# Two-layer hybrid block with attention, mLSTM, spatial gating and branch merging

A Trainium2 kernel in Tile, and a series of changes to it. Each change is traced through the code, then its result is given.

Each of two layers streams weight units through `take`, which loads the current unit and the next one. Every raw half is split into a high part `wh` on `act` and a remainder `wl` on `dve`, and products are summed in PSUM from high and low parts. The generator `dense` projects the normalised input `xT` unit by unit, while the generator `mixers` runs full attention, windowed attention and the mLSTM heads; `interleave` alternates their instructions and honours the `need` marks. Branch results and gates go to DRAM in `ydram` and `sgd`, `merge` reloads and combines them, and `finish` applies the output projection, the residual and the next layer's normalisation. Tiles come from pools with a fixed number of slots per tag, and the accesses to each tile order the engines.

## The inputs

The reference program's inputs, by name, type and shape:

~~~text
x: float32 [1, 512, 1024]
c: float32 [1, 1024]
ctx: float32 [1, 256, 1024]
c_ctx: float32 [1024]
w_mod: float32 [2, 1024, 3072]
b_mod: float32 [2, 3072]
g_pre: float32 [2, 1024]
g_post: float32 [2, 1024]
w_in: float32 [2, 1024, 10768]
a_q_norm: float32 [2, 64]
a_k_norm: float32 [2, 64]
w_sink: float32 [2, 8]
sg_ln_g: float32 [2, 512]
sg_ln_b: float32 [2, 512]
sg_w: float32 [2, 4, 128, 128]
sg_b: float32 [2, 4, 128]
m_conv: float32 [2, 3, 1536]
m_b_i: float32 [2, 2, 4]
m_b_f: float32 [2, 2, 4]
m_norm: float32 [2, 512]
w_branch: float32 [2, 4, 512, 1024]
w_out: float32 [2, 1024, 1024]
~~~

## The kernel

This version passes the check below. Parts that the changes do not touch are left out, as marked.

~~~python
from contextlib import ExitStack
import numpy as np
import concourse.bass as bass
import concourse.tile as tile
from concourse import mybir
from concourse._compat import with_exitstack
F32 = mybir.dt.float32
F32R = mybir.dt.float32r
AF = mybir.ActivationFunctionType
ALU = mybir.AluOpType
AX = mybir.AxisListType
PSUM = bass.MemoryType.PSUM
DRAM = bass.MemoryType.DRAM
D = 1024
KT = 8
XT = 4
NT = 6
NTOK = 768
SEQ = 512
EPS = 1e-6
NEG = -1.0e30
UW = 2176
# ... lines 23 to 45 left out
IN_UNITS = _in_units()
UNIT_POS = {n: i for i, n in enumerate([n for n in IN_UNITS if n != "a_kv"])}
MERGE0 = 6672
RATIO = (1.4, 1.4)
@with_exitstack
def tile_hybrid_block(ctx, tc, A, out):
    nc = tc.nc
    sy, act, dve, pool, pe = nc.sync, nc.scalar, nc.vector, nc.gpsimd, nc.tensor
    const = ctx.enter_context(tc.tile_pool(name="const", bufs=1))
    xtp = ctx.enter_context(tc.tile_pool(name="xt", bufs=1))
    wp = ctx.enter_context(tc.tile_pool(name="w", bufs=2))
    bigp = ctx.enter_context(tc.tile_pool(name="big", bufs=4))
    mp = ctx.enter_context(tc.tile_pool(name="m", bufs=8))
    vp = ctx.enter_context(tc.tile_pool(name="v", bufs=2))
    tp = ctx.enter_context(tc.tile_pool(name="t", bufs=2))
    yp = ctx.enter_context(tc.tile_pool(name="y", bufs=8))
    ps_s = ctx.enter_context(tc.tile_pool(name="ps_s", bufs=2, space=PSUM))
    ps_b = ctx.enter_context(tc.tile_pool(name="ps_b", bufs=1, space=PSUM))
    ps_d = ctx.enter_context(tc.tile_pool(name="ps_d", bufs=3, space=PSUM))
    dp = ctx.enter_context(tc.tile_pool(name="dram", bufs=1, space=DRAM))
    def S():
        return ps_s.tile([128, 1024], F32, tag="s", name="s")
    def B():
        return ps_b.tile([128, 512], F32, tag="b", name="b")
    def DB():
        return ps_d.tile([128, 512], F32, tag="d", name="d")
    def BIG(shape, dt=F32):
        return bigp.tile(shape, dt, tag="big", name="big")
    def M(n=768, dt=F32):
        return mp.tile([128, n], dt, tag="m", name="m")
    def V6(shape, dt=F32):
        return vp.tile(shape, dt, tag="v", name="v")
    def T1():
        return tp.tile([128, 256], F32, tag="t1", name="t1", bufs=5)
    def ST():
        return tp.tile([128, 512], F32, tag="st", name="st", bufs=3)
    def XS(p=128, n=256):
        return tp.tile([p, n], F32, tag="xs", name="xs", bufs=4)
    def YD(n):
        return yp.tile([128, n], F32, tag="yd", name="yd")
    def YX(n):
        return yp.tile([128, n], F32, tag="yx", name="yx", bufs=12)
    def G48(n=48):
        return yp.tile([128, n], F32, tag="g", name="g", bufs=3)
    def v3(ap, k):
        return ap.rearrange("p (k n) -> p k n", k=k)
    def bc(ap, shape):
        return ap.to_broadcast(shape)
    def rd(ap):
        return ap.bitcast(F32)
    def cload(name, shape, src):
        t = const.tile(shape, F32, tag=name, name=name)
        sy.dma_start(out=t, in_=src)
        return t
    ident = cload("ident", [128, 128], A["c_ident"])
    sel = cload("sel", [5, 2], A["c_sel"])
    mask = cload("mask", [128, 2, 128], A["c_mask"])
# ... lines 103 to 105 left out
    ones = const.tile([128, 128], F32, tag="ones", name="ones")
    dve.memset(ones, 1.0)
    mhalf = const.tile([128, 8], F32, tag="mhalf", name="mhalf")
    dve.memset(mhalf, -0.5)
    FIRST = ["a_kv", "a_q0"]
    FILL = ["a_q1", "g_v0", "g_v1", "g_u0", "g_u1", "w_kv", "w_q0", "w_q1", "m_o0", "m0", "m1", "m2",
            "gate0_0", "gate0_1", "m_o1", "m3", "m4", "m5",
            "gate1_0", "gate1_1", "gate2_0", "gate2_1", "gate3_0", "gate3_1"]
    BRANCHES = (0, 1, 3, 2)
    stream = [("mod", 0, i) for i in range(8)]
    for l in range(2):
        stream += [("in", l, n) for n in FIRST + FILL]
        for bi, b in enumerate(BRANCHES):
            for j in range(KT):
                stream.append(("br", l, b, j))
                if l == 0 and bi == 2:
                    stream.append(("mod", 1, j))
                if bi == 3 and j >= 4:
                    stream.append(("mod", l, j + 4))
        stream += [("out", l, i) for i in range(4)]
    def src_of(d):
        if d[0] == "mod":
            return A["w_mod"][d[1], d[2]], 2048
        if d[0] == "in":
            if d[2] == "a_kv":
                return A["w_akv"][d[1]], 2176
            return A["w_in"][d[1], UNIT_POS[d[2]]], 2048
        if d[0] == "br":
            return A["w_br"][d[1], d[2], d[3]], 1536
        return A["w_out"][d[1], d[2]], 2048
    ready = {}
    state = {"next": 0}
    def emit_load(i):
        src, n = src_of(stream[i])
        wh = wp.tile([128, UW], F32R, tag="wh", name="wh")
        wl = wp.tile([128, UW], F32R, tag="wl", name="wl")
        hn = n // 2
        for j in range(2):
            raw = wp.tile([128, UW // 2], F32, tag="wr", name="wr", bufs=3)
            sy.dma_start(out=raw[:, :hn], in_=src[:, j * hn:(j + 1) * hn])
            sl = slice(j * hn, (j + 1) * hn)
            act.copy(wh[:, sl], raw[:, :hn])
            dve.tensor_sub(wl[:, sl], raw[:, :hn], rd(wh[:, sl]))
        ready[i] = (wh, wl)
    def take(d):
        i = state["next"]
        assert stream[i] == d, (stream[i], d)
        state["next"] = i + 1
        for j in (i, i + 1):
            if j < len(stream) and j not in ready:
                emit_load(j)
        return ready[i]
    def mm(o, l, r, start, stop):
        pe.matmul(o, l, r, start=start, stop=stop)
    cT = const.tile([128, KT, 2], F32, tag="cT", name="cT")
    sy.dma_start(out=cT, in_=A["c_both"])
    cth = const.tile([128, KT, 2], F32, tag="cth", name="cth")
    act.activation(cth, cT, AF.Tanh, scale=0.5)
    dve.scalar_tensor_tensor(out=cT, in0=cth, scalar=1.0, in1=cT, op0=ALU.add, op1=ALU.mult)
    sT = const.tile([128, KT, 4], F32R, tag="sT", name="sT")
    act.copy(sT[:, :, 0:2], cT)
    dve.tensor_sub(sT[:, :, 2:4], cT, rd(sT[:, :, 0:2]))
    modc = {}
    gate_g = {}
    def mod_unit(l, i):
        wh, wl = take(("mod", l, i))
        wh, wl = v3(wh[:, :2048], 8), v3(wl[:, :2048], 8)
        ps = DB()
        for k in range(KT):
            mm(ps[:4, :256], sT[:, k, :], wh[:, k, :], k == 0, False)
            mm(ps[:4, :256], sT[:, k, :], wl[:, k, :], False, k == KT - 1)
        rows = T1()[:5, :]
        sy.dma_start(out=rows[4:5, :], in_=A["b_mod"][l, i:i + 1, :])
        act.mul(rows[:4, :], ps[:4, :256], 0.5)
        if i < 8:
            if i == 0:
                modc[l] = const.tile([128, KT, 4], F32, tag="modc", name="modc", bufs=2)
                gp = const.tile([128, KT], F32, tag="gpre", name="gpre", bufs=2)
                sy.dma_start(out=gp, in_=A["g_pre"][l])
                modc[l, "g"] = gp
            pc = DB()
            mm(pc[:, 0:2], rows[:, 0:128], sel[:, 0:2], True, True)
            mm(pc[:, 2:4], rows[:, 128:256], sel[:, 0:2], True, True)
            mc = modc[l]
            act.copy(mc[:, i, 2:4], pc[:, 0:2])
            dve.tensor_scalar(mc[:, i, 0:2], pc[:, 2:4], 1.0, modc[l, "g"][:, i:i + 1],
                              op0=ALU.add, op1=ALU.mult)
        else:
            o = (i - 8) * 256
            gpb = T1()
            sy.dma_start(out=gpb, in_=bc(A["g_post"][l, :, o:o + 256], [128, 256]))
            g = M(512)
            ns = 2 if l == 0 else 1
            for s in range(ns):
                pc = DB()
                mm(pc[:, :256], bc(sel[:, s:s + 1], [5, 128]), rows, True, True)
                dve.tensor_mul(g[:, s * 256:(s + 1) * 256], pc[:, :256], gpb)
            gate_g[l, i - 8] = g
    def rstd(r, ss, n, cnt, eps, post=1.0):
        dve.tensor_scalar(r, ss, 1.0 / cnt, eps, op0=ALU.mult, op1=ALU.add)
        pool.tensor_tensor(out=r, in0=r, in1=mhalf[:, :n], op=ALU.pow)
        if post != 1.0:
            dve.tensor_scalar(r, r, post, None, op0=ALU.mult)
        return r
    xT = {}
    def new_xT():
        xT["h"] = xtp.tile([128, KT, NTOK], F32R, tag="xh", name="xh")
        xT["l"] = xtp.tile([128, KT, NTOK], F32R, tag="xl", name="xl")
    def prologue():
        xa = []
        for i in range(2):
            xx = BIG([128, 3, D])
            for t in range(3 * i, 3 * i + 3):
                sy.dma_start(out=xx[:, t - 3 * i, :], in_=A["x"][t] if t < XT else A["ctx"][t - XT])
                xa.append(xx[:, t - 3 * i, :])
        for t in range(NT):
            ss = YD(2)
            for h in range(2):
                jk = ST()
                act.activation(jk, xa[t][:, h * 512:(h + 1) * 512], AF.Square, accum_out=ss[:, h:h + 1])
            s1 = YD(1)
            dve.tensor_add(s1, ss[:, 0:1], ss[:, 1:2])
            r = rstd(YD(1), s1, 1, 1024.0, EPS)
            dve.tensor_scalar(xa[t], xa[t], r[:, 0:1], None, op0=ALU.mult)
        new_xT()
        for j in range(KT):
            mod_unit(0, j)
            ps = S()
            for t in range(NT):
                pe.transpose(ps[:, t * 128:(t + 1) * 128], xa[t][:, j * 128:(j + 1) * 128], ident)
            tmp = M(768)
            mc = modc[0]
            act.activation(tmp[:, :SEQ], ps[:, :SEQ], AF.Identity, bias=mc[:, j, 2:3], scale=mc[:, j, 0:1])
            act.activation(tmp[:, SEQ:], ps[:, SEQ:NTOK], AF.Identity, bias=mc[:, j, 3:4], scale=mc[:, j, 1:2])
            dve.tensor_copy(xT["h"][:, j, :], tmp)
            dve.tensor_sub(xT["l"][:, j, :], tmp, rd(xT["h"][:, j, :]))
    TOK_US = 2.65
    def in_unit(l, name):
        n = 272 if name == "a_kv" else 256
        wh, wl = take(("in", l, name))
        return v3(wh[:, :8 * n], 8), v3(wl[:, :8 * n], 8)
    def tok_mm(w, n, t):
        wh, wl = w
        ps = DB()
        ts = slice(t * 128, t * 128 + 128)
        for k in range(KT):
            h, lo = xT["h"][:, k, ts], xT["l"][:, k, ts]
            mm(ps[:, :n], h, wh[:, k, :n], k == 0, False)
            mm(ps[:, :n], h, wl[:, k, :n], False, False)
            mm(ps[:, :n], lo, wh[:, k, :n], False, k == KT - 1)
        return ps
    SEGX, SEGC = slice(0, SEQ), slice(SEQ, NTOK)
    def seg_mm(wh, wl, mh, ml, nk, seg):
        ps = DB()
        n = seg.stop - seg.start
        for k in range(nk):
            mm(ps[:, :n], wh(k), mh(k)[:, seg], k == 0, False)
            mm(ps[:, :n], wh(k), ml(k)[:, seg], False, False)
            mm(ps[:, :n], wl(k), mh(k)[:, seg], False, k == nk - 1)
        return ps[:, :n]
    def xh_k(k):
        return xT["h"][:, k, :]
    def xl_k(k):
        return xT["l"][:, k, :]
    def x_seg(w, c, seg):
        wh, wl = w
        cs = slice(c * 128, c * 128 + 128)
        return seg_mm(lambda k: wh[:, k, cs], lambda k: wl[:, k, cs], xh_k, xl_k, KT, seg)
    def seg_us(seg, passes=24):
        return passes * 0.217 * (seg.stop - seg.start) / 512.0
    def rope_tables(g):
        tab = tp.tile([128, 2, XT, 64], F32, tag="tab", name="tab", bufs=1)
        gv = bc(g.rearrange("p (o d) -> p o d", o=1), [128, XT, 64])
        dve.tensor_mul(tab[:, 0], cosT, gv)
        dve.tensor_mul(tab[:, 1], sinT, gv)
        return tab[:, 0], tab[:, 1]
    def head_prep(ps, st, nh, t, g, tabs):
        n = nh * 64
        e = T1()
        ev = e[:, :n].rearrange("p (h d) -> p h d", h=nh)
        act.copy(e[:, :n], ps[:, :n])
        if g is not None:
            act.activation(st[:, :n], ps[:, :n], AF.Square)
            ss = YD(4)
# ... lines 290 to 293 left out
        if t >= XT:
            if g is not None:
                dve.tensor_mul(ev, ev, bc(g.rearrange("p (o d) -> p o d", o=1), [128, nh, 64]))
            return ev
        a = T1()
        av = a[:, :n].rearrange("p (h d) -> p h d", h=nh)
        dve.tensor_mul(av, ev, bc(tabs[0][:, t:t + 1, :], [128, nh, 64]))
        dve.tensor_mul(ev, ev, bc(tabs[1][:, t:t + 1, :], [128, nh, 64]))
        dve.tensor_add(av[:, :, 0:32], av[:, :, 0:32], ev[:, :, 32:64])
        dve.tensor_add(av[:, :, 32:64], av[:, :, 32:64], ev[:, :, 0:32])
        return av
    def turn(st, dst):
        pt = DB()
        for h in range(4):
            pe.transpose(pt[:, h * 128:(h + 1) * 128], st[:, h * 128:(h + 1) * 128], ident)
        act.copy(dst, v3(pt, 4))
    def q_unit(l, name, g, dst, nq):
        w = in_unit(l, name)
        qT = BIG([128, 4, NTOK], F32R)
        dst.append(qT)
        tabs = rope_tables(g) if g is not None else (cosT, sinT)
        pend = None
        for t in range(nq):
            ps = tok_mm(w, 256, t)
            if pend is not None:
                turn(*pend)
            st = ST()
            fv = head_prep(ps, st, 4, t, g, tabs)
            sv = st.rearrange("p (h s d) -> p h s d", h=4, s=2)
            act.copy(sv[:, :, 0, :].bitcast(F32R), fv)
            dve.tensor_sub(sv[:, :, 1, :].bitcast(F32R), fv, sv[:, :, 0, :])
            pend = (st, qT[:, :, t * 128:(t + 1) * 128])
            yield TOK_US + 0.44
        turn(*pend)
    def kv_unit(l, name, g, kT, Vt, after=None):
        w = in_unit(l, name)
        tabs = rope_tables(g) if g is not None else (cosT, sinT)
        pend = None
        for t in range(NT):
            ps = tok_mm(w, 272 if name == "a_kv" else 256, t)
            if pend is not None:
                turn(*pend)
            pv = ps[:, 128:256].rearrange("p (h d) -> p h d", h=2)
            act.copy(Vt[:, t, :, 0:64], pv)
            dve.tensor_sub(Vt[:, t, :, 64:128], pv, rd(Vt[:, t, :, 0:64]))
            if after is not None:
                after(t, ps)
            st = ST()
            fv = head_prep(ps, st, 2, t, g, tabs)
            sv = st.rearrange("p (h s d) -> p h s d", h=2, s=4)
            act.copy(sv[:, :, 0, :].bitcast(F32R), fv)
            act.copy(sv[:, :, 1, :].bitcast(F32R), fv)
            dve.tensor_sub(sv[:, :, 2, :].bitcast(F32R), fv, sv[:, :, 0, :])
            dve.tensor_sub(sv[:, :, 3, :].bitcast(F32R), fv, sv[:, :, 0, :])
            pend = (st, kT[:, :, t * 128:(t + 1) * 128])
            yield TOK_US + 0.44
        turn(*pend)
    def gate_unit(l, b, i, sgd, segs):
        w = in_unit(l, f"gate{b}_{i}")
        for c in range(2):
            for seg in segs:
                ps = x_seg(w, c, seg)
                n = seg.stop - seg.start
                th = ST()
                act.activation(th[:, :n], ps, AF.Tanh, scale=0.5)
                dve.scalar_tensor_tensor(out=th[:, :n], in0=th[:, :n], scalar=1.0, in1=ps,
                                         op0=ALU.add, op1=ALU.mult)
                sy.dma_start(out=sgd[b, 2 * i + c][:, seg], in_=th[:, :n])
                yield seg_us(seg)
    def mo_unit(l, i, om, nq):
        w = in_unit(l, f"m_o{i}")
        o = V6([128, 2, NTOK])
        for k in range(2):
            om[2 * i + k] = o[:, k, :]
            c0 = (2 * i + k) * 128
            sy.dma_start(out=v3(o[:, k, :nq * 128], nq),
                         in_=bc(A["m_norm"][l, :, c0:c0 + 128].rearrange("o (c d) -> o c d", c=1), [128, nq, 128]))
        for t in range(nq):
            ps = tok_mm(w, 256, t)
            th = T1()
            act.activation(th, ps[:, :256], AF.Tanh, scale=0.5)
            ot = o[:, :, t * 128:(t + 1) * 128]
            dve.scalar_tensor_tensor(out=ot, in0=v3(th, 2), scalar=1.0, in1=ot, op0=ALU.add, op1=ALU.mult)
            yield TOK_US
    def m_unit(l, i, taps, zb):
        w = in_unit(l, f"m{i}")
        for c in range(2):
# ... lines 381 to 385 left out
            z = zb[h][:, r, :]
            segs = [SEGX] if (l == 1 and r == 0) else [SEGX, SEGC]
            for seg in segs:
                ps = x_seg(w, c, seg)
# ... lines 390 to 392 left out
                dve.scalar_tensor_tensor(out=zz[:, 1:], in0=ps[:, :n - 1], scalar=taps[:, j, 0:1],
                                         in1=zz[:, 1:], op0=ALU.mult, op1=ALU.add)
                dve.scalar_tensor_tensor(out=zz[:, :n - 1], in0=ps[:, 1:], scalar=taps[:, j, 2:3],
                                         in1=zz[:, :n - 1], op0=ALU.mult, op1=ALU.add)
                th = ST()
                act.activation(th[:, :n], zz, AF.Tanh, scale=0.5)
                dve.scalar_tensor_tensor(out=zz, in0=th[:, :n], scalar=1.0, in1=zz,
                                         op0=ALU.add, op1=ALU.mult)
                yield seg_us(seg)
    def gelu2(dst, ps, n):
        e, sq = T1(), T1()
        act.copy(e[:, :n], ps)
        act.activation(sq[:, :n], ps, AF.Square)
        dve.tensor_scalar(sq[:, :n], sq[:, :n], 0.044715, 1.0, op0=ALU.mult, op1=ALU.add)
        dve.tensor_mul(sq[:, :n], sq[:, :n], e[:, :n])
        act.activation(sq[:, :n], sq[:, :n], AF.Tanh, scale=float(np.sqrt(2.0 / np.pi)))
        dve.scalar_tensor_tensor(out=dst, in0=sq[:, :n], scalar=1.0, in1=e[:, :n], op0=ALU.add, op1=ALU.mult)
    def spatial(l, ydram, nq):
        rows = V6([128, 3, 512])
        lng, lnb, sgw = rows[:, 0, :], rows[:, 1, :], rows[:, 2, :]
        sy.dma_start(out=lng, in_=bc(A["sg_ln_g"][l], [128, 512]))
        sy.dma_start(out=lnb, in_=bc(A["sg_ln_b"][l], [128, 512]))
        sy.dma_start(out=v3(sgw, 4), in_=A["sg_w"][l])
        sgb = const.tile([128, 4], F32, tag="sgb", name="sgb")
        sy.dma_start(out=sgb, in_=A["sg_b"][l])
        V = BIG([128, NT, 512])
        for i in range(2):
            w = in_unit(l, f"g_v{i}")
            for t in range(nq):
                ps = tok_mm(w, 256, t)
                gelu2(V[:, t, i * 256:(i + 1) * 256], ps[:, :256], 256)
                if i == 1:
                    spatial_mix(V[:, t, :], lng, lnb, sgw, sgb)
                yield TOK_US + (0.9 if i else 0.0)
        for i in range(2):
            w = in_unit(l, f"g_u{i}")
            for t in range(nq):
                ps = tok_mm(w, 256, t)
                gu = T1()
                gelu2(gu, ps[:, :256], 256)
                v = V[:, t, i * 256:(i + 1) * 256]
                dve.tensor_mul(v, v, gu)
                pt = DB()
                for g in range(2):
                    pe.transpose(pt[:, g * 128:(g + 1) * 128], v[:, g * 128:(g + 1) * 128], ident)
                ys = T1()
                act.mul(ys, pt[:, :256], 0.5)
                sy.dma_start(out=ydram[2, 2 * i:2 * i + 2, :, t * 128:(t + 1) * 128].rearrange("g p t -> p g t"),
                             in_=v3(ys, 2))
                yield TOK_US + 0.22
    def spatial_mix(v, lng, lnb, sgw, sgb):
        mu = YD(1)
        dve.reduce_sum(out=mu, in_=v, axis=AX.X)
        nmu = YD(1)
        dve.tensor_scalar(nmu, mu, -1.0 / 512.0, None, op0=ALU.mult)
        dve.tensor_scalar(v, v, nmu[:, 0:1], None, op0=ALU.add)
        ss = YD(1)
        jk = ST()
        act.activation(jk, v, AF.Square, accum_out=ss)
        r = rstd(YD(1), ss, 1, 512.0, 4.0 * EPS)
        dve.scalar_tensor_tensor(out=v, in0=v, scalar=r[:, 0:1], in1=lng, op0=ALU.mult, op1=ALU.mult)
        dve.tensor_add(v, v, lnb)
        ps = DB()
        for g in range(4):
            gs = slice(g * 128, (g + 1) * 128)
            mm(ps[:, gs], sgw[:, gs], v[:, gs], True, True)
        for g in range(4):
            gs = slice(g * 128, (g + 1) * 128)
            act.activation(v[:, gs], ps[:, gs], AF.Identity, bias=sgb[:, g:g + 1])
    def attend_scores(qT, kv, kT, hl, pair, mode, sc, sink):
        is_x = pair[0] < XT
        Ps = []
        for t in pair:
            ps = S()
            qs = qT[:, hl, t * 128:(t + 1) * 128]
            if not is_x:
                pieces = [(0, 512, 256)]
                cols = {4: 0, 5: 128}
                n = 256
            elif mode == "A":
                pieces = [(0, 0, 512), (512, 512, 256)]
                cols = {j: 128 * j for j in range(6)}
                n = 768
            else:
                loc = [j for j in (t - 1, t, t + 1) if 0 <= j < XT]
                cols = {4: 0, 5: 128}
# ... lines 479 to 483 left out
                n = 256 + 128 * len(loc)
            for (pc, kc, cn) in pieces:
                mm(ps[:, pc:pc + cn], qs, kT[:, 2 * kv, kc:kc + cn], True, False)
                mm(ps[:, pc:pc + cn], qs, kT[:, 2 * kv + 1, kc:kc + cn], False, True)
            if is_x and mode == "W":
                if len(loc) == 3:
                    mv = ps[:, 256:768].rearrange("p (a b) -> p a b", a=2)[:, :, 0:128]
                    dve.tensor_add(mv, mv, mask)
                elif loc[0] == t:
                    dve.tensor_add(ps[:, 384:512], ps[:, 384:512], mask[:, 1, :])
                else:
                    dve.tensor_add(ps[:, 256:384], ps[:, 256:384], mask[:, 0, :])
            mx, nm, sm = YX(1), YX(1), YX(1)
            dve.reduce_max(out=mx, in_=ps[:, :n], axis=AX.X)
            if sink is None:
                dve.tensor_scalar(nm, mx, -sc, None, op0=ALU.mult)
            else:
                dve.tensor_scalar(nm, mx, -sc, sink[0], op0=ALU.mult, op1=ALU.min)
            P = M(n)
            act.activation(P, ps[:, :n], AF.Exp, bias=nm[:, 0:1], scale=sc, accum_out=sm)
            if sink is not None:
                es = YX(1)
                act.activation(es, sink[1], AF.Exp, bias=nm[:, 0:1])
                dve.tensor_add(sm, sm, es)
            dve.reciprocal(sm, sm)
            dve.tensor_scalar(P, P, sm[:, 0:1], None, op0=ALU.mult)
            Ps.append((P, cols))
            yield 0.0011 * n
        return Ps
    def attend_values(Ps, Vt, kv, pair, mode, yT, hl):
        is_x = pair[0] < XT
        if not is_x:
            groups = [[(4, 0, 2), (5, 0, 2)]]
        elif mode == "A":
            groups = [[(j, 0, 2) for j in range(3)], [(j, 0, 2) for j in range(3, 6)]]
        else:
            c0, c1 = Ps[0][1], Ps[1][1]
            both = [j for j in range(XT) if j in c0 and j in c1]
            single = [(j, 0, 1) for j in range(XT) if j in c0 and j not in c1]
            single += [(j, 1, 1) for j in range(XT) if j in c1 and j not in c0]
            groups = [[(4, 0, 2), (5, 0, 2)] + single, [(j, 0, 2) for j in both]]
# ... lines 525 to 554 left out
    def attention(l, mode, b, ydram, res):
        pairs = [(0, 1), (2, 3)] + ([(4, 5)] if l == 0 else [])
        sc = 0.125
        if mode == "W":
            sk = const.tile([128, 16], F32, tag="sink", name="sink")
# ... lines 560 to 562 left out
        for kv in range(2):
# ... lines 564 to 577 left out
            res["done"].add(("x" + mode, kv))
    def finish_attend(pend, ydram, b, mode):
        Ps, Vt, kv, pair, yT, hl, hp = pend
        yield from attend_values(Ps, Vt, kv, pair, mode, yT, hl)
        if hl % 2 == 1:
            sy.dma_start(out=ydram[b, 2 * kv + hp][:, pair[0] * 128:pair[0] * 128 + 256], in_=yT)
    KAPPA = 0.25 * 128.0 ** -0.5
    ORDER = ([4, 5, 0, 1, 2, 3], [5, 4, 3, 2, 1, 0])
    def gate_setup(l):
        G = const.tile([128, 2, 2, NT, 4], F32, tag="gates", name="gates")
        bia = const.tile([128, 16], F32, tag="gbias", name="gbias")
        sy.dma_start(out=bia, in_=bc(A["m_b"][l], [128, 16]))
        def after(t, ps):
            dve.tensor_add(G[:, :, :, t, :].rearrange("p a d h -> p (a d) h"),
                           ps[:, 256:272].rearrange("p (a h) -> p a h", a=4),
                           bia.rearrange("p (a h) -> p a h", a=4))
        return G, after
    def gate_math(l, G):
# ... lines 596 to 608 left out
        bs = const.tile([128, 48], F32, tag="gb", name="gb")
        bl = const.tile([128, 48], F32, tag="gbl", name="gbl")
# ... lines 611 to 613 left out
        u = const.tile([128, 2, 32], F32, tag="gu", name="gu")
# ... lines 615 to 619 left out
        ca = const.tile([64, 128], F32, tag="gca", name="gca")
        cb = const.tile([64, 128], F32, tag="gcb", name="gcb")
# ... lines 622 to 640 left out
        uc = const.tile([128, 128], F32, tag="guc", name="guc")
# ... lines 642 to 644 left out
        MP = const.tile([128, 2, 32], F32, tag="gmp", name="gmp")
        ML = const.tile([128, 2, 24], F32, tag="gml", name="gml")
# ... lines 647 to 662 left out
        fl2 = const.tile([128, 48], F32, tag="gfl", name="gfl")
        act.activation(fl2, Mt, AF.Exp, scale=-1.0)
        dve.tensor_scalar(fl2, fl2, 2.0, None, op0=ALU.mult)
        wk = const.tile([128, 48], F32, tag="gwk", name="gwk")
# ... lines 667 to 670 left out
        aa = const.tile([128, 48], F32, tag="gaa", name="gaa")
# ... lines 672 to 679 left out
        nmd = dp.tile([64, 128], F32, name=f"nmd{l}")
# ... lines 681 to 683 left out
    def mlstm_head(l, h, gm, zb, om, nq, ydram):
# ... lines 685 to 706 left out
        W, Q, KW = [], [], []
# ... lines 708 to 730 left out
        C = [None, None]
# ... lines 732 to 780 left out
    def dense(l, ydram, sgd, res, units):
        nq = NT if l == 0 else XT
        segs = [SEGX, SEGC] if l == 0 else [SEGX]
        for name in units:
            if name in ("a_kv", "w_kv"):
                kT = BIG([128, 4, NTOK], F32R)
                Vt = V6([128, NT, 2, 128], F32R)
                res[name[0].upper()] = (kT, Vt, [])
                if name == "a_kv":
                    gq = const.tile([128, 64], F32, tag="gq", name="gq")
                    gk = const.tile([128, 64], F32, tag="gk", name="gk")
                    sy.dma_start(out=gq, in_=bc(A["a_q_norm"][l], [128, 64]))
                    sy.dma_start(out=gk, in_=bc(A["a_k_norm"][l], [128, 64]))
                    res["gq"] = gq
                    G, after = gate_setup(l)
                    res["G"] = G
                    yield from kv_unit(l, name, gk, kT, Vt, after)
                else:
                    yield from kv_unit(l, name, None, kT, Vt)
            elif name[1:3] == "_q":
                m = name[0].upper()
                if m == "W":
                    yield ("need", ("xA", int(name[3])))
                yield from q_unit(l, name, res["gq"] if m == "A" else None, res[m][2], nq)
                res["done"].add((m, int(name[3])))
            elif name.startswith("gate"):
                yield from gate_unit(l, int(name[4]), int(name[6]), sgd, segs)
            elif name.startswith("m_o"):
                yield ("need", ("xA", 1) if name == "m_o0" else ("xW", 1))
                yield from mo_unit(l, int(name[3]), res["om"], nq)
            elif name == "g_v0":
                yield from spatial(l, ydram, nq)
            elif name[0] == "m":
                i = int(name[1])
                if i == 0:
                    taps = const.tile([128, 12, 3], F32, tag="taps", name="taps")
                    sy.dma_start(out=taps, in_=A["m_conv"][l])
                    res["taps"] = taps
                yield from m_unit(l, i, res["taps"], res["zb"])
                for h in range(4):
                    if 2 * i + 2 >= 3 * h + 3:
                        res["done"].add(("M", h))
    def mixers(l, ydram, res):
        nq = NT if l == 0 else XT
        yield from attention(l, "A", 0, ydram, res)
        gm = yield from gate_math(l, res["G"])
        yield from attention(l, "W", 1, ydram, res)
        for h in range(4):
            yield ("need", ("M", h))
            yield from mlstm_head(l, h, gm, res["zb"].pop(h), res["om"][h], nq, ydram)
            res["done"].add(("xM", h))
    def interleave(X, Dn, res, ratio):
        done = res["done"]
        credit = 0.0
        held = None
        live = True
        def dstep():
            nonlocal held, live
            if held is not None:
                if held not in done:
                    return None
                held = None
            for r in Dn:
                if isinstance(r, tuple):
                    if r[1] not in done:
                        held = r[1]
                        return None
                    continue
                return r
            live = False
            return None
        for c in X:
            if isinstance(c, tuple):
                while c[1] not in done:
                    r = dstep()
                    assert r is not None, (c, held)
                    credit -= r
                credit = max(credit, -8.0)
                continue
            credit += c * ratio
            while credit > 0 and live:
                r = dstep()
                if r is None:
                    break
                credit -= r
        while live:
            r = dstep()
            assert r is not None or not live, held
    def merge(l, ydram, sgd):
        want_c = l == 0
        n = NTOK if want_c else SEQ
        segs = [SEGX, SEGC] if want_c else [SEGX]
        zb = [BIG([128, 4, NTOK]), BIG([128, 4, NTOK])]
        zs = {}
        for bi, b in enumerate(BRANCHES):
            gh, gl = BIG([128, 4, NTOK], F32R), BIG([128, 4, NTOK], F32R)
            for k in range(4):
                yt, sg = M(768), M(768)
                sy.dma_start(out=yt[:, :n], in_=ydram[b, k][:, :n])
                sy.dma_start(out=sg[:, :n], in_=sgd[b, k][:, :n])
                dve.tensor_mul(yt[:, :n], yt[:, :n], sg[:, :n])
                act.copy(gh[:, k, :n], yt[:, :n])
                dve.tensor_sub(gl[:, k, :n], yt[:, :n], rd(gh[:, k, :n]))
            for j in range(KT):
                wh, wl = take(("br", l, b, j))
                mh, ml = v3(wh[:, :1024], 8), v3(wl[:, :1024], 8)
                bh, bl = v3(wh[:, 1024:1536], 4), v3(wl[:, 1024:1536], 4)
                z = zb[j // 4][:, j % 4, :]
                th = M(768)
                for seg in segs:
                    ps = seg_mm(lambda k: mh[:, k, :], lambda k: ml[:, k, :], xh_k, xl_k, KT, seg)
                    act.activation(th[:, seg], ps, AF.Tanh, scale=0.5)
                ps = S()
                for k in range(4):
                    for (wt, m, first, last) in ((bh, gh, k == 0, False), (bh, gl, False, False),
                                                 (bl, gh, False, k == 3)):
                        for seg in segs:
                            mm(ps[:, seg], wt[:, k, :], m[:, k, seg], first, last)
                dst = z if bi == 0 else th
                dve.scalar_tensor_tensor(out=dst[:, :n], in0=th[:, :n], scalar=1.0, in1=ps[:, :n],
                                         op0=ALU.add, op1=ALU.mult)
                if bi > 0:
                    dve.tensor_add(z[:, :n], z[:, :n], th[:, :n])
                if bi == 3 and j < 4:
                    if j % 2 == 0:
                        vh = V6([128, 2, NTOK], F32R)
                    lo = M(768, F32R)
                    split_z(z, vh[:, j % 2, :], lo, n)
                    zs[j] = (vh[:, j % 2, :], lo)
                if l == 0 and bi == 2:
                    mod_unit(1, j)
                if bi == 3 and j >= 4:
                    mod_unit(l, j + 4)
        bh, bl = BIG([128, 4, NTOK], F32R), BIG([128, 4, NTOK], F32R)
        for j in range(4, KT):
            split_z(zb[1][:, j - 4, :], bh[:, j - 4, :], bl[:, j - 4, :], n)
            zs[j] = (bh[:, j - 4, :], bl[:, j - 4, :])
        return zs
    def split_z(z, h, lo, n):
        act.copy(h[:, :n], z[:, :n])
        dve.tensor_sub(lo[:, :n], z[:, :n], rd(h[:, :n]))
    def finish(l, zs, xdram):
        nq = NT if l == 0 else XT
        ob = [BIG([128, 3, D]), BIG([128, 3, D])]
        sst = const.tile([128, NT, 4], F32, tag="sst", name="sst")
        if l == 0:
            new_xT()
        for u in range(4):
            wh, wl = take(("out", l, u))
            wh, wl = v3(wh[:, :2048], 8), v3(wl[:, :2048], 8)
            us = slice(u * 256, u * 256 + 256)
            for t in range(nq):
                ps = DB()
                ts = slice(t * 128, t * 128 + 128)
                for k in range(KT):
                    h, lo = zs[k]
# ... lines 937 to 939 left out
                o = ob[t // 3][:, t % 3, :]
                dve.tensor_copy(o[:, us], ps[:, :256])
                jk = T1()
                act.activation(jk, ps[:, :256], AF.Square, accum_out=sst[:, t, u:u + 1])
                if u == 3:
                    finish_tile(l, t, o, sst, xdram)
    def finish_tile(l, t, o, sst, xdram):
        s1 = YD(1)
        dve.reduce_sum(out=s1, in_=sst[:, t, :], axis=AX.X)
        r = rstd(YD(1), s1, 1, 1024.0, 16.0 * EPS)
        if l == 0:
            src = A["x"][t] if t < XT else A["ctx"][t - XT]
        else:
            src = xdram[t]
        si = 0 if t < XT else 1
        ss = YD(2)
        xr = []
        for h in range(2):
            hs = slice(h * 512, h * 512 + 512)
            x = ST()
            sy.dma_start(out=x, in_=src[:, hs])
            for u in range(2 * h, 2 * h + 2):
                us = slice(u * 256, u * 256 + 256)
                dve.scalar_tensor_tensor(out=o[:, us], in0=o[:, us], scalar=r[:, 0:1],
                                         in1=gate_g[l, u][:, si * 256:si * 256 + 256], op0=ALU.mult, op1=ALU.mult)
            dve.tensor_add(o[:, hs], o[:, hs], x)
        if l == 1:
            sy.dma_start(out=out[t], in_=o)
            return
        if t < XT:
            sy.dma_start(out=xdram[t], in_=o)
        for h in range(2):
            jk = ST()
            act.activation(jk, o[:, h * 512:(h + 1) * 512], AF.Square, accum_out=ss[:, h:h + 1])
        s2 = YD(1)
        dve.tensor_add(s2, ss[:, 0:1], ss[:, 1:2])
        r2 = rstd(YD(1), s2, 1, 1024.0, EPS)
        ps = S()
        for j in range(KT):
            if j % 4 == 0:
                st = ST()
                dve.tensor_scalar(st, o[:, j * 128:j * 128 + 512], r2[:, 0:1], None, op0=ALU.mult)
            pe.transpose(ps[:, j * 128:(j + 1) * 128], st[:, (j % 4) * 128:(j % 4) * 128 + 128], ident)
        mc = modc[1]
        tsl = slice(t * 128, t * 128 + 128)
        for q in range(2):
            tmp = ST()
            for j in range(4):
                jj = 4 * q + j
                act.activation(tmp[:, j * 128:(j + 1) * 128], ps[:, jj * 128:(jj + 1) * 128], AF.Identity,
                               bias=mc[:, jj, 2 + si:3 + si], scale=mc[:, jj, si:si + 1])
            hs = xT["h"][:, 4 * q:4 * q + 4, tsl]
            act.copy(hs, v3(tmp, 4))
            dve.tensor_sub(xT["l"][:, 4 * q:4 * q + 4, tsl], v3(tmp, 4), rd(hs))
    xdram = dp.tile([XT, 128, D], F32, name="x1")
    prologue()
    for l in range(2):
        ydram = dp.tile([4, 4, 128, NTOK], F32, name=f"yd{l}")
        sgd = dp.tile([4, 4, 128, NTOK], F32, name=f"sg{l}")
        res = {"done": set(), "om": {}, "zb": {}}
        for _ in dense(l, ydram, sgd, res, FIRST):
            pass
        res["done"].add(("A", 0))
        interleave(mixers(l, ydram, res), dense(l, ydram, sgd, res, FILL), res, RATIO[l])
        zs = merge(l, ydram, sgd)
        finish(l, zs, xdram)
_OUTS = [((4, 128, 1024), "float32")]
def _layout(I):
    f = lambda n: np.asarray(I[n])
    c = np.ascontiguousarray
    r = {}
    r["x"] = f("x").reshape(4, 128, D)
    r["ctx"] = f("ctx").reshape(2, 128, D)
    both = np.stack([f("c").reshape(D), f("c_ctx").reshape(D)], axis=-1)
    r["c_both"] = c(both.reshape(KT, 128, 2).transpose(1, 0, 2))
    def tiles(w, k):
        return c(w.reshape(k, 128, w.shape[-1]).transpose(1, 0, 2)).reshape(128, -1)
# ... lines 1017 to 1068 left out
def kernel(**inputs):
# ... lines 1070 to 1073 left out
    for name, a in _layout(inputs).items():
        a = np.ascontiguousarray(a)
        arrays[f"in_{name}_dram"] = a
        aps[name] = nc.dram_tensor(f"in_{name}_dram", a.shape, mybir.dt.from_np(a.dtype), kind="ExternalInput").ap()
    shape, dtype = _OUTS[0]
    out = nc.dram_tensor("out_0_dram", shape, mybir.dt.from_np(np.dtype(dtype)), kind="ExternalOutput").ap()
# ... lines 1080 to 1084 left out
~~~

## The check

Each version is built for the chip and then run in the instruction-level simulator with its race detector on. The run must end, and the outputs must be finite and agree with the reference within bounds. A version can fail by a data race (a PSUM bank conflict among them), a semaphore race, a deadlock, NaN or inf, wrong values, a read of memory that it has not written, or a refusal by the build. The simulator fills memory that was never written with NaN and refuses most reads of bytes that still belong to an earlier tile. Tile gives a tile its slot at its first write; tiles of one tag take their slots in the order in which the code first writes them, while other ready work may be reordered; a deadlock over slots is found when the kernel is built.

## Change 1, to the kernel above

~~~diff
--- before.py
+++ after.py
@@ -422,7 +422,9 @@
                 ps = tok_mm(w, 256, t)
                 gelu2(V[:, t, i * 256:(i + 1) * 256], ps[:, :256], 256)
                 if i == 1:
-                    spatial_mix(V[:, t, :], lng, lnb, sgw, sgb)
+                    spatial_norm(V[:, t, :], lng, lnb)
+                    if t >= 2:
+                        spatial_mix(V[:, t - 2, :], sgw, sgb)
                 yield TOK_US + (0.9 if i else 0.0)
         for i in range(2):
             w = in_unit(l, f"g_u{i}")
@@ -432,15 +434,17 @@
                 gelu2(gu, ps[:, :256], 256)
                 v = V[:, t, i * 256:(i + 1) * 256]
                 dve.tensor_mul(v, v, gu)
-                pt = DB()
-                for g in range(2):
-                    pe.transpose(pt[:, g * 128:(g + 1) * 128], v[:, g * 128:(g + 1) * 128], ident)
-                ys = T1()
-                act.mul(ys, pt[:, :256], 0.5)
-                sy.dma_start(out=ydram[2, 2 * i:2 * i + 2, :, t * 128:(t + 1) * 128].rearrange("g p t -> p g t"),
-                             in_=v3(ys, 2))
+                pend = (v, ydram[2, 2 * i:2 * i + 2, :, t * 128:(t + 1) * 128])
                 yield TOK_US + 0.22
-    def spatial_mix(v, lng, lnb, sgw, sgb):
+            turn_out(*pend)
+    def turn_out(v, dst):
+        pt = DB()
+        for g in range(2):
+            pe.transpose(pt[:, g * 128:(g + 1) * 128], v[:, g * 128:(g + 1) * 128], ident)
+        ys = T1()
+        act.mul(ys, pt[:, :256], 0.5)
+        sy.dma_start(out=dst.rearrange("g p t -> p g t"), in_=v3(ys, 2))
+    def spatial_norm(v, lng, lnb):
         mu = YD(1)
         dve.reduce_sum(out=mu, in_=v, axis=AX.X)
         nmu = YD(1)
@@ -452,6 +456,7 @@
         r = rstd(YD(1), ss, 1, 512.0, 4.0 * EPS)
         dve.scalar_tensor_tensor(out=v, in0=v, scalar=r[:, 0:1], in1=lng, op0=ALU.mult, op1=ALU.mult)
         dve.tensor_add(v, v, lnb)
+    def spatial_mix(v, sgw, sgb):
         ps = DB()
         for g in range(4):
             gs = slice(g * 128, (g + 1) * 128)
~~~

The change splits normalisation from `spatial_mix`, issues the mix two tiles later, and moves the `g_u` transposes, scaling and store into `turn_out`, called on `pend`. Two things are to be checked: whether `spatial_mix` reaches every one of the `nq` tiles of `V` before the `g_u` product reads it, and whether `turn_out` writes every block of `ydram[2]` that `merge` loads.

In the `g_v1` pass `spatial_norm` runs at every `t`, and `spatial_mix(V[:, t - 2, :], sgw, sgb)` only where `t >= 2`. In layer 0 `nq` is 6, so tiles 0 to 3 are mixed. No other printed line calls `spatial_mix`: tiles 4 and 5 meet `dve.tensor_mul(v, v, gu)` normalised but unmixed. Their values are wrong yet finite, so only a comparison of the output would show them.

In the `g_u` loop each `t` rebinds `pend`, and `turn_out(*pend)` stands after the `t` loop. It runs once per `i`, on the pair that `t = 5` left. Its DMA fills columns 640 to 767 of blocks `2 * i` and `2 * i + 1`, and no other printed line stores the product.

`merge` takes branch 2 last of `BRANCHES` and loads `ydram[b, k][:, :n]` with `n = NTOK`. Columns 0 to 639 of 768 were never written in layer 0's `ydram[2]`, so five of six token blocks arrive as NaN. That load precedes any output that the unmixed tiles could spoil.

Verdict: it produces NaN or inf.

Result: the version produced NaN or inf.

~~~text
NonfiniteError: yd0_580 has 81920 nan elements, 83.33333333333334%
~~~

## Change 2, to the kernel above

~~~diff
--- before.py
+++ after.py
@@ -194,13 +194,13 @@
             o = (i - 8) * 256
             gpb = T1()
             sy.dma_start(out=gpb, in_=bc(A["g_post"][l, :, o:o + 256], [128, 256]))
-            g = M(512)
-            ns = 2 if l == 0 else 1
-            for s in range(ns):
+            h, o = (i - 8) // 2, (i % 2) * 256
+            for s in range(2 if l == 0 else 1):
+                if i % 2 == 0:
+                    gate_g[l, h, s] = M(512)
                 pc = DB()
                 mm(pc[:, :256], bc(sel[:, s:s + 1], [5, 128]), rows, True, True)
-                dve.tensor_mul(g[:, s * 256:(s + 1) * 256], pc[:, :256], gpb)
-            gate_g[l, i - 8] = g
+                dve.tensor_mul(gate_g[l, h, s][:, o:o + 256], pc[:, :256], gpb)
     def rstd(r, ss, n, cnt, eps, post=1.0):
         dve.tensor_scalar(r, ss, 1.0 / cnt, eps, op0=ALU.mult, op1=ALU.add)
         pool.tensor_tensor(out=r, in0=r, in1=mhalf[:, :n], op=ALU.pow)
@@ -213,6 +213,7 @@
         xT["l"] = xtp.tile([128, KT, NTOK], F32R, tag="xl", name="xl")
     def prologue():
         xa = []
+        emit_load(0)
         for i in range(2):
             xx = BIG([128, 3, D])
             for t in range(3 * i, 3 * i + 3):
@@ -958,10 +959,8 @@
             hs = slice(h * 512, h * 512 + 512)
             x = ST()
             sy.dma_start(out=x, in_=src[:, hs])
-            for u in range(2 * h, 2 * h + 2):
-                us = slice(u * 256, u * 256 + 256)
-                dve.scalar_tensor_tensor(out=o[:, us], in0=o[:, us], scalar=r[:, 0:1],
-                                         in1=gate_g[l, u][:, si * 256:si * 256 + 256], op0=ALU.mult, op1=ALU.mult)
+            dve.scalar_tensor_tensor(out=o[:, hs], in0=o[:, hs], scalar=r[:, 0:1], in1=gate_g[l, h, si],
+                                     op0=ALU.mult, op1=ALU.mult)
             dve.tensor_add(o[:, hs], o[:, hs], x)
         if l == 1:
             sy.dma_start(out=out[t], in_=o)
@@ -989,7 +988,7 @@
                 act.activation(tmp[:, j * 128:(j + 1) * 128], ps[:, jj * 128:(jj + 1) * 128], AF.Identity,
                                bias=mc[:, jj, 2 + si:3 + si], scale=mc[:, jj, si:si + 1])
             hs = xT["h"][:, 4 * q:4 * q + 4, tsl]
-            act.copy(hs, v3(tmp, 4))
+            dve.tensor_copy(hs, v3(tmp, 4))
             dve.tensor_sub(xT["l"][:, 4 * q:4 * q + 4, tsl], v3(tmp, 4), rd(hs))
     xdram = dp.tile([XT, 128, D], F32, name="x1")
     prologue()
@@ -997,8 +996,10 @@
         ydram = dp.tile([4, 4, 128, NTOK], F32, name=f"yd{l}")
         sgd = dp.tile([4, 4, 128, NTOK], F32, name=f"sg{l}")
         res = {"done": set(), "om": {}, "zb": {}}
-        for _ in dense(l, ydram, sgd, res, FIRST):
-            pass
+        ga, gb = (dense(l, ydram, sgd, res, [n]) for n in FIRST)
+        for g, n in ((ga, 3), (gb, 3 if l == 0 else 1), (ga, 9), (gb, 9)):
+            for _ in range(n):
+                next(g, None)
         res["done"].add(("A", 0))
         interleave(mixers(l, ydram, res), dense(l, ydram, sgd, res, FILL), res, RATIO[l])
         zs = merge(l, ydram, sgd)
~~~

The change regroups `gate_g` by half and segment, loads unit 0 at the start of the prologue, moves one copy to `dve`, and alternates the `a_kv` and `a_q0` units. Two things are to be checked: whether the eight `m` slots always leave one for `th` in `merge` beside `lo` and `gate_g`, and whether `a_kv` can finish reading the one-slot `tab` without waiting on `a_q0`'s tiles.

In layer 0's `merge`, `bi == 3` keeps four `lo` tiles of tag `m` for `finish`. `mod_unit` adds two `gate_g` tiles at `i = 8` and two at `i = 10`, in steps `j = 4` and `j = 6`. At `j = 7` all eight slots hold tiles that `finish` and `finish_tile` read, and `th` is a ninth. `finish` needs `zs[7]`, which is built through that `th`, so this place is stuck too, but it lies behind `FIRST`.

In `FIRST`, `ga` runs three steps, `a_kv` tiles 0 to 2. `gb` then enters `q_unit`, whose `rope_tables(g)` writes a second `tab`. The single slot stays held until `a_kv` tile 3, below `XT`, has multiplied by `tabs`.

Those multiplications read tile 3's `e`, of tag `t1`. Earlier in that tag's order stands `a` of `a_q0` tile 0, first written by the `dve.tensor_mul(av, ev, ...)` that reads the second `tab`. The second `tab` waits for tile 3, tile 3's `e` for `a`, and `a` for the second `tab`. The circle closes before `merge` is reached.

Verdict: it deadlocks.

Result: the version deadlocked.

~~~text
DeadlockException: Deadlock detected!
Tile gu_17092 (needed by I-17093, InstMemset from kernel.py::616) is waiting for a slot of tag 'gu' (without tag= or offset=, a tile's tag is its name) of pool 'const' (bufs=1); all of that tag's slots are held by gu_4351.
Tile gmp_17137 (needed by I-17139, InstMemset from kernel.py::648) is waiting for a slot of tag 'gmp' (without tag= or offset=, a tile's tag is its name) of pool 'const' (bufs=1); all of that tag's slots are held by gmp_4437.
Tile tab_768 (needed by I-769, InstTensorTensor from kernel.py::280) is waiting for a slot of tag 'tab' (without tag= or offset=, a tile's tag is its name) of pool 't' (bufs=1); all of that tag's slots are held by tab_601.
[cut]
~~~

## Change 3, to the kernel above

~~~diff
--- before.py
+++ after.py
@@ -307,13 +307,14 @@
         for h in range(4):
             pe.transpose(pt[:, h * 128:(h + 1) * 128], st[:, h * 128:(h + 1) * 128], ident)
         act.copy(dst, v3(pt, 4))
+    TILES = (4, 5, 0, 1, 2, 3)
     def q_unit(l, name, g, dst, nq):
         w = in_unit(l, name)
         qT = BIG([128, 4, NTOK], F32R)
         dst.append(qT)
         tabs = rope_tables(g) if g is not None else (cosT, sinT)
         pend = None
-        for t in range(nq):
+        for t in [t for t in TILES if t < nq]:
             ps = tok_mm(w, 256, t)
             if pend is not None:
                 turn(*pend)
~~~

The change makes `q_unit` visit its token tiles in the order of `TILES`, context tiles 4 and 5 first, leaving out those not below `nq`. Two things are to be checked: whether each `pend` pairs `st` with its own tile's columns of `qT` and is turned, the last included, and whether the filtered order covers every tile below `nq` exactly once in both layers.

Each step builds `pend = (st, qT[:, :, t * 128:(t + 1) * 128])` from the same `t` that it passes to `tok_mm` and `head_prep`. The next step calls `turn(*pend)` before it takes a new `st`, whichever tile that step handles, and the call after the loop turns tile 3, the last in both layers. The destination travels with `st`, so the order of visits cannot shift a column.

`TILES` names 0 to 5 once each. In layer 0 `nq` is `NT`, 6, and all six pass the filter, filling the 768 columns of `qT`. In layer 1 `nq` is `XT`, 4, which leaves 0, 1, 2, 3; `pairs` adds `(4, 5)` only where `l == 0`, so the other columns are not asked for.

For `t >= XT`, `head_prep` returns before it reads `tabs`. Tiles 0 to 3 therefore read the one-slot `tab` in the last four steps of `a_q0`, all of them ahead of the `rope_tables` of `a_q1` in the code. No read of the older `tab` depends on the newer one.

Verdict: it passes the check.

Result: the version passed the check.
